# A change to a kernel

A Trainium2 kernel in raw Bass. Each change is traced through the code before it is run; then its result is given, and at the end why.

## The inputs

From the reference program:

~~~python
D_MODEL = 1024
BATCH = 1
SEQ = 256
DEPTH = 2
HEAD_DIM = 64
FOX_HEADS = 6
DIL_KV_HEADS = 4
DIL_PATTERNS = ((128, 1), (512, 4), (2048, 16))
DIL_Q_HEADS = DIL_KV_HEADS * len(DIL_PATTERNS)
MOBA_HEADS = 6
MOBA_BLOCK = 256
MOBA_TOPK = 3
Q_BLOCK = 128
ROPE_THETA = 500000.0
ROPE_DIM = HEAD_DIM // 4
N_BRANCH = 3
D_FF = -(-(8 * D_MODEL) // (3 * 256)) * 256
LN_EPS = 1e-5
DN_ALPHA = (2 * DEPTH) ** 0.25
DN_BETA = (8 * DEPTH) ** -0.25
IN_SIZES = (FOX_HEADS * HEAD_DIM, FOX_HEADS * HEAD_DIM, FOX_HEADS * HEAD_DIM, FOX_HEADS,
            DIL_Q_HEADS * HEAD_DIM, DIL_KV_HEADS * HEAD_DIM, DIL_KV_HEADS * HEAD_DIM,
            MOBA_HEADS * HEAD_DIM, MOBA_HEADS * HEAD_DIM, MOBA_HEADS * HEAD_DIM,
            N_BRANCH * D_MODEL)
D_IN = sum(IN_SIZES)
kernel_name = 'hybrid_fox_dilated_moba_deepnorm'
_drawn_inputs = setup_inputs
def setup_inputs(seed: int = 0) -> dict:
    key = jax.random.key(seed)
    ks = jax.random.split(key, 20)
    f32 = jnp.float32
    in_scales = (1.0, 1.0, DN_BETA, 0.1, 1.0, 1.0, DN_BETA, 1.0, 1.0, DN_BETA, 1.0)
    col_scale = jnp.concatenate([jnp.full((n,), sc, f32) for n, sc in zip(IN_SIZES, in_scales)])
    wa = FOX_HEADS * HEAD_DIM
    wb = DIL_KV_HEADS * HEAD_DIM
    wc = MOBA_HEADS * HEAD_DIM
    nrm = lambda k, shp: jax.random.normal(k, shp, f32)
    return {
        'x': nrm(ks[0], (BATCH, SEQ, D_MODEL)),
        'ln_in_g': 1.0 + 0.02 * nrm(ks[1], (D_MODEL,)),
        'ln_in_b': 0.02 * nrm(ks[2], (D_MODEL,)),
        'w_in': nrm(ks[3], (DEPTH, D_MODEL, D_IN)) * D_MODEL ** -0.5 * col_scale,
        'b_f': jax.random.uniform(ks[4], (DEPTH, FOX_HEADS), f32, 2.0, 6.0),
        'w_pa': nrm(ks[5], (DEPTH, wa, D_MODEL)) * wa ** -0.5,
        'w_pb': nrm(ks[6], (DEPTH, wb, D_MODEL)) * wb ** -0.5,
        'w_pc': nrm(ks[7], (DEPTH, wc, D_MODEL)) * wc ** -0.5,
        'w_o': nrm(ks[8], (DEPTH, D_MODEL, D_MODEL)) * D_MODEL ** -0.5 * DN_BETA,
        'ln1_g': 1.0 + 0.02 * nrm(ks[9], (DEPTH, D_MODEL)),
        'ln1_b': 0.02 * nrm(ks[10], (DEPTH, D_MODEL)),
        'w_gate': nrm(ks[11], (DEPTH, D_MODEL, D_FF)) * D_MODEL ** -0.5,
        'w_up': nrm(ks[12], (DEPTH, D_MODEL, D_FF)) * D_MODEL ** -0.5,
        'w_down': nrm(ks[13], (DEPTH, D_FF, D_MODEL)) * D_FF ** -0.5 * DN_BETA,
        'ln2_g': 1.0 + 0.02 * nrm(ks[14], (DEPTH, D_MODEL)),
        'ln2_b': 0.02 * nrm(ks[15], (DEPTH, D_MODEL)),
    }
def setup_inputs(seed=0):
    import zlib
    import numpy as np
    out = dict(_drawn_inputs(seed))
    spreads = {}
    factors = {'b_f': 32.824}
    for name, (base, spread) in spreads.items():
        noise = np.random.default_rng([zlib.crc32(name.encode()), seed]).standard_normal(out[name].shape)
        drawn = base * np.exp(spread * noise) if base else spread * noise
        out[name] = __import__('jax').numpy.asarray(drawn.astype(out[name].dtype))
    for name, factor in factors.items():
        out[name] = (out[name] * factor).astype(out[name].dtype)
    return out
~~~

## The kernel

This version passes the check below. Parts that the changes do not touch are left out, as marked.

~~~python
import math
from contextlib import ExitStack
import concourse.bass as bass
from concourse import mybir
F32 = mybir.dt.float32
F32R = mybir.dt.float32r
I32 = mybir.dt.int32
ALU = mybir.AluOpType
ACT = mybir.ActivationFunctionType
P = 128
D_MODEL, SEQ, DEPTH = 1024, 256, 2
HEAD_DIM, ROPE_HALF = 64, 8
ROPE_THETA = 500000.0
FOX_HEADS, DIL_KV_HEADS, MOBA_HEADS = 6, 4, 6
DIL_PATTERNS = ((128, 1), (512, 4), (2048, 16))
GROUPS = len(DIL_PATTERNS)
D_FF = 2816
LN_EPS = 1e-5
ALPHA = (2 * DEPTH) ** 0.25
SCALE = HEAD_DIM ** -0.5
TT = SEQ // P
KT = D_MODEL // P
NW = 512
D_IN = 6662
GATE0 = D_IN - 3 * D_MODEL
BIG = 1e30
TOP = 3e38
QKV = [
# ... lines 29 to 37 left out
BRANCH_KT = [3, 2, 3]
BRANCH_HEADS = [FOX_HEADS, DIL_KV_HEADS, MOBA_HEADS]
K_PAIR = [3, 6, 3]
HI_SLOTS, RAW_SLOTS = 5, 3
PAIRS = [h // 2 for h in BRANCH_HEADS]
HELD = 3
STAGES = 2
FFN_CHUNKS = D_FF // 256
def layer_pieces(layer, w):
    def rows(m, k0, nk, c0, width):
        return m[layer, k0 * P:(k0 + nk) * P, c0:c0 + width].rearrange("(k p) n -> p k n", p=P)
    out = {}
    order = []
    def piece(name, transfers, nk, cols):
        out[name] = (transfers, nk, cols)
        order.append(name)
    for c, (c0, width, _) in enumerate(QKV):
        for half in range(2):
            piece(("qkv", c, half), [(rows(w["w_in"], 4 * half, 4, c0, width), 0, width)], 4, width)
    for b, name in enumerate(("w_pa", "w_pb", "w_pc")):
        for n in range(2):
            for half in range(2):
                c0 = GATE0 + b * D_MODEL + n * NW
                piece(("gate", b, n, half), [(rows(w["w_in"], 4 * half, 4, c0, NW), 0, NW)], 4, NW)
        for n in range(2):
            piece(("proj", b, n), [(rows(w[name], 0, BRANCH_KT[b], n * NW, NW), 0, NW)], BRANCH_KT[b], NW)
    for half in range(2):
        for n in range(2):
            piece(("wo", half, n), [(rows(w["w_o"], 4 * half, 4, n * NW, NW), 0, NW)], 4, NW)
    def gate_up(c):
        for half in range(2):
            piece(("gu", c, half), [(rows(w["w_gate"], 4 * half, 4, c * 256, 256), 0, 256),
                                    (rows(w["w_up"], 4 * half, 4, c * 256, 256), 256, 256)], 4, NW)
    def down(c):
        piece(("down", c), [(rows(w["w_down"], 2 * c, 2, 0, D_MODEL), 0, D_MODEL)], 2, D_MODEL)
    gate_up(0)
    gate_up(1)
    down(0)
    for c in range(2, FFN_CHUNKS):
        gate_up(c)
        if c < FFN_CHUNKS - HELD + 1:
            down(c - 1)
    for c in range(FFN_CHUNKS - HELD, FFN_CHUNKS):
        down(c)
    return order, out
class Counts:
    def __init__(self):
        self.n = {}
    def next(self, key):
        self.n[key] = self.n.get(key, 0) + 1
        return self.n[key]
def write_plan(orders, base):
    plan = []
# ... lines 91 to 93 left out
    def bank(b):
        return b, count.next(("bank", b))
    def aux_bank():
        aux[0] += 1
        return bank(6 + aux[0] % 2)
    def turn(src, buf, k0, nk, t, dst, dst_k0, ready):
        use = aux_bank()
        plan.append(("turn", src, buf, k0, nk, t, dst, dst_k0, use, ready, count.next("turn")))
        return use
# ... lines 103 to 105 left out
    def split_hi():
        i = split_next[0]
        if i < total:
            plan.append(("hi", i, release.get(i - HI_SLOTS)))
            lo_waiting.append(i)
            split_next[0] += 1
    freed = [0]
    def split_lo():
        if lo_waiting:
            plan.append(("lo", lo_waiting.pop(0)))
    release = {}
    def mm(i, t, lhs, outs, frees, lhs_ready, full=()):
        while lo_waiting and lo_waiting[0] <= i:
            split_lo()
        split_lo()
        if freed[0]:
            freed[0] -= 1
            split_hi()
        plan.append(("mm", i, t, lhs, outs, frees and not full, lhs_ready, full))
        if frees:
            release[i] = ("filled", full[-1]) if full else ("used", count.next("used"))
            freed[0] += 1
    norm = [0]
    def statistics(srcs, times):
        plan.append(("statistics", list(srcs.items()), times))
    def scale(t):
        norm[0] += 1
        norm_n[t] = norm[0]
        plan.append(("scale", t, norm[0]))
    def split_to(i):
        while lo_waiting and lo_waiting[0] <= i:
            split_lo()
    A, B, C, D, E, F = 1, 3, 4, 3, 2, 2
    def second_norm(blocks, piece0):
        if blocks == A:
            split_to(piece0 + D)
            scale(1)
        if blocks == B:
            turn_x(1, 0)
        if blocks == C:
            turn_x(1, 1)
    turned = {}
    norm_n = {}
    def turn_x(t, *halves):
        for j in halves:
            turned[t, j] = turn("x", 0, 4 * j, 4, t, "act", 4 * j, ("x", 2 * (norm_n[t] - 1) + j + 1))
    statistics({t: None for t in range(TT)}, 1)
    scale(0)
    split_hi()
    split_lo()
    turn_x(0, 0, 1)
    split_hi()
    split_lo()
    scale(1)
    for _ in range(HI_SLOTS - 2):
        split_hi()
    staged = [0]
    events = []
    for layer, order in enumerate(orders):
        at = {name: base[layer] + n for n, name in enumerate(order)}
        g0 = 3 * layer
# ... lines 167 to 204 left out
        def attend(ticks):
            due = y_due[:1]
            del y_due[:1]
            if ticks and mid[0]:
                half_tick()
                mid[0] = False
            elif ticks and tick_at[0] < len(units) + 2:
                tick()
                mid[0] = True
            for b, t in due:
                y_turned[b, t] = turn("y", 0, 0, BRANCH_KT[b], t, "y", 3 * ((g0 + b) % 2),
                                      ("bank", last_y[b, t]))
        def flush():
            for entry in list(later):
                entry[0] -= 1
                if entry[0] == 0:
                    later.remove(entry)
                    entry[1]()
        def qkv_done(c, t, use):
            segs = []
            col = 0
            for kind, b, first, width in QKV[c][2]:
                segs.append((kind, b, first, col, width))
                col += width
            ev = None
            for kind, b, first, col, width in segs:
                if kind == "qk":
                    staged[0] += 1
                    ev = dict(e=staged[0], b=b, pair=first, np=width // P, t=t, rope=b > 0, g=g0 + b, col=col)
            plan.append(("spread", layer, c, t, use, segs, ev, last_y[0, TT - 1] if c == 7 else None))
            if ev is not None:
                ev["rope_n"] = count.next("rope") if ev["rope"] else 0
                ev["use"] = use
                events.append(ev)
                ev["prev"] = events[-1 - STAGES] if len(events) > STAGES else None
                def turn_qk(ev=ev):
                    ev["bank"] = aux_bank()
                    qk_last[ev["b"]] = ev["bank"]
                    plan.append(("turn_qk", ev))
                later.append([2 if c > 2 else 1, turn_qk])
        def qkv(c, t, halves, use, frees, tick_too):
            for half in halves:
                mm(at[("qkv", c, half)], t, ("act", 4 * half), [(use, 0, QKV[c][1], half == 0, half == 1)],
                   frees, turned[t, half], (use,) if half else ())
                if tick_too and not (half == 1):
                    attend(c > 3)
                    flush()
            if halves[-1] == 1:
                if (c, t) == (3, 0):
                    plan.append(("forget_sum", layer, aux_bank()))
                if tick_too:
                    attend(c > 3 or t == TT - 1)
                flush()
                qkv_done(c, t, use)
        for t in range(TT):
            for c in range(2):
                use0 = bank(2 * c + t)
                for half in range(2):
                    if t == 0 and layer:
                        second_norm(2 * c + half, at[("qkv", 0, 0)])
                    if t == 0 and layer == 0 and 2 * c + half == E:
                        turn_x(1, 0)
                    if t == 0 and layer == 0 and 2 * c + half == F:
                        turn_x(1, 1)
                    qkv(c, t, (half,), use0, t == TT - 1, False)
            if t == 0 and layer:
                second_norm(4, 0)
            if t == 0 and layer == 0 and 4 == E:
                turn_x(1, 0)
            if t == 0 and layer == 0 and 4 == F:
                turn_x(1, 1)
        for c in range(2, len(QKV)):
            use = [bank(2 * (c % 2) + t) for t in range(TT)]
            for half in range(2):
# ... lines 279 to 283 left out
        def gates(b):
            for n in range(2):
                use = [bank(2 * n + t) for t in range(TT)]
                for half in range(2):
                    for t in range(TT):
                        mm(at[("gate", b, n, half)], t, ("act", 4 * half), [(use[t], 0, NW, half == 0, half == 1)],
                           t == TT - 1, turned[t, half], (use[t],) if half else ())
                        if half:
                            plan.append(("gate", n, t, use[t], merged_done.get((n, t)) if b == 2 else None))
                        attend(True)
                        flush()
        def turn_merged(n, t):
            turned["m", n, t] = turn("merged", 0, 4 * n, 4, t, "act", 4 * n, ("merge", merged_done[n, t]))
        def proj(b):
            for n in range(2):
                for t in range(TT):
                    use = bank(2 * n + t)
                    if (b, n, t) == (2, 1, 0):
                        turn_merged(0, 0)
                    mm(at[("proj", b, n)], t, ("y", 3 * ((g0 + b) % 2)), [(use, 0, NW, True, True)],
                       t == TT - 1, y_turned[b, t], (use,))
                    plan.append(("merge", b, n, t, use))
                    if b > 0:
# ... lines 307 to 313 left out
        wo_use = {}
        for t in range(TT):
            wo_use[t] = [bank(2 * n + t) for n in range(2)]
            for half in range(2):
                for n in range(2):
                    if t == 1 and half == 1 and n == 1:
                        turn_x(0, 0)
                    mm(at[("wo", half, n)], t, ("act", 4 * half), [(wo_use[t][n], 0, NW, half == 0, half == 1)],
                       t == TT - 1, turned["m", half, t], (wo_use[t][n],) if half else ())
                    if half == 0 and t == 0:
                        turn_merged(1, n)
# ... lines 325 to 330 left out
        def gu_bank():
            gu_use[0] += 1
            return bank(4 + gu_use[0] % 2)
        def gate_up(c, t, half, use, frees):
            mm(at[("gu", c, half)], t, ("act", 4 * half), [(use, 0, NW, half == 0, half == 1)],
               frees, turned[t, half], (use,) if half else ())
            if half:
                hid[c, t] = use
                plan.append(("hidden", c, t, use, count.next("hid")))
        def turn_hid(c, t):
            turned["h", c, t] = turn("hid", c % 2, 0, 2, t, "y", 2 * (c % 3), ("bank", hid[c, t]))
        down_use = {t: None for t in range(TT)}
        def down(c, t, frees):
            if c == 0:
                down_use[t] = [bank(2 * n + t) for n in range(2)]
            last = c == FFN_CHUNKS - 1
            mm(at[("down", c)], t, ("y", 2 * (c % 3)),
               [(down_use[t][n], n * NW, NW, c == 0, last) for n in range(2)],
               frees, turned["h", c, t], tuple(down_use[t]) if last else ())
        for t in range(TT):
# ... lines 351 to 389 left out
TABLE_COLS = P + SEQ + GROUPS * SEQ + 2 * TT * ROPE_HALF
def norm_params(d, j):
    if j == 0:
        return d["ln_in_g"], d["ln_in_b"]
    layer, second = (j - 1) // 2, (j - 1) % 2
    name = "ln2" if second else "ln1"
    return d[name + "_g"][layer], d[name + "_b"][layer]
def trunk(nc, d):
    orders, pieces, base = [], [], []
    for layer in range(DEPTH):
# ... lines 400 to 403 left out
    PLAN = write_plan(orders, base)
    with ExitStack() as ctx:
        def sb(name, shape, dtype=F32):
            return ctx.enter_context(nc.sbuf_tensor(name, shape, dtype))
        def sem(name):
            return ctx.enter_context(nc.semaphore(name))
        bank = [ctx.enter_context(nc.psum_tensor(f"bank{b}", [P, 512], F32)) for b in range(8)]
        raw = [sb(f"raw{s}", [P, 2048]) for s in range(RAW_SLOTS)]
        w_hi = [sb(f"w_hi{s}", [P, 2048], F32R) for s in range(HI_SLOTS)]
        w_lo = [sb(f"w_lo{s}", [P, 2048], F32R) for s in range(HI_SLOTS)]
        x = [sb(f"x{t}", [P, D_MODEL]) for t in range(TT)]
        hi = {n: sb(n + "_hi", [P, k, SEQ], F32R) for n, k in
              (("act", KT), ("y", 6))}
        lo = {n: sb(n + "_lo", [P, k, SEQ], F32R) for n, k in
              (("act", KT), ("y", 6))}
# ... lines 419 to 426 left out
        gain_bias = shared[:, 0:2 * D_MODEL].rearrange("p (a n) -> p a n", a=2)
        prob_t = sb("prob_t", [P, 2 * SEQ])
        y = sb("y", [P, TT, 384])
        act_fn = [sb(f"act_fn{s}", [P, 512]) for s in range(4)]
        merged = [sb(f"merged{t}", [P, D_MODEL]) for t in range(TT)]
        tables = sb("tables", [P, TABLE_COLS])
        cum_row = sb("cum_row", [P, SEQ], F32R)
        pick = sb("pick", [P, FOX_HEADS], F32R)
        neg_max = sb("neg_max", [P, 8])
        denom = sb("denom", [P, 8])
# ... lines 437 to 442 left out
        logf_hi = sb("logf_hi", [P, TT, P], F32R)
        logf_lo = sb("logf_lo", [P, TT, P], F32R)
# ... lines 445 to 448 left out
        mean_var = sb("mean_var", [P, TT, 2])
        var_eps = sb("var_eps", [P, TT])
        half_var = sb("half_var", [P, TT])
        rstd = sb("rstd", [P, TT])
        newton = sb("newton", [P, TT])
        col = 0
        def table(width):
            nonlocal col
            col += width
            return tables[:, col - width:col]
# ... lines 459 to 462 left out
        cos = table(TT * ROPE_HALF).rearrange("p (t i) -> p t i", t=TT)
        sin = table(TT * ROPE_HALF).rearrange("p (t i) -> p t i", t=TT)
        raw_full = [sem(f"raw_full{s}") for s in range(RAW_SLOTS)]
        filled = [sem(f"filled{b}") for b in range(8)]
        drained = [sem(f"drained{b}") for b in range(8)]
        hi_done = sem("hi_done")
        lo_done = sem("lo_done")
        piece_used = sem("piece_used")
        turn_hi = sem("turn_hi")
# ... lines 472 to 476 left out
        x_ready = sem("x_ready")
        x_loaded = [sem(f"x_loaded{t}") for t in range(TT)]
        gb_loaded = sem("gb_loaded")
        ident_loaded = sem("ident_loaded")
        tables_loaded = sem("tables_loaded")
        neg_abs_ready = sem("neg_abs_ready")
        log_ready = sem("log_ready")
        logf_ready = sem("logf_ready")
        logf_hi_done = sem("logf_hi_done")
        logf_lo_done = sem("logf_lo_done")
        logf_zeroed = sem("logf_zeroed")
# ... lines 488 to 490 left out
        dve_own = sem("dve_own")
        pool_own = sem("pool_own")
        out_done = sem("out_done")
        raw_count, so_far = [], [0] * RAW_SLOTS
        for i, (transfers, _, _) in enumerate(pieces):
            so_far[i % RAW_SLOTS] += 16 * len(transfers)
            raw_count.append(so_far[i % RAW_SLOTS])
        def weights(ring, i, n_rows):
            _, nk, cols = pieces[i]
            return ring[i % n_rows][:, 0:nk * cols]
        def source(src, buf, k, t):
            if src == "x":
                return x[t][:, k * P:(k + 1) * P]
            if src == "y":
                return y[:, t, k * P:(k + 1) * P]
            if src == "merged":
                return merged[t][:, k * P:(k + 1) * P]
            return act_fn[2 * buf + t][:, 256 + k * P:256 + (k + 1) * P]
        def group_view(ap, groups, width):
            return ap[:, 0:groups * width].rearrange("p (g k) -> p g k", g=groups)
        block = ctx.enter_context(nc.Block())
        @block.sync
        def _(sp):
            def load_gain_bias(j):
                g, b = norm_params(d, j)
                if j % 2:
                    b_pt, n_pt = last_probs
                    sp.wait_ge(filled[b_pt], n_pt)
                elif j:
                    sp.wait_ge(x_ready, 2 * TT * j)
                sp.dma_start(gain_bias[:, 0, :], g.partition_broadcast(P)).then_inc(gb_loaded, 16)
                sp.dma_start(gain_bias[:, 1, :], b.partition_broadcast(P)).then_inc(gb_loaded, 16)
            last_probs = None
            for t in range(TT):
                sp.dma_start(x[t][:, :], d["x"][t * P:(t + 1) * P, :]).then_inc(x_loaded[t], 16)
            sp.dma_start(tables[:, 0:P], d["tables"][:, 0:P]).then_inc(ident_loaded, 16)
            load_gain_bias(0)
            norms, put_off = 0, None
            for step in PLAN:
                if step[0] == "hi":
                    i = step[1]
                    transfers, nk, cols = pieces[i]
                    if i >= RAW_SLOTS:
                        sp.wait_ge(lo_done, i - RAW_SLOTS + 1)
                    dst = weights(raw, i, RAW_SLOTS).rearrange("p (k n) -> p k n", k=nk)
                    for src, c0, width in transfers:
                        sp.dma_start(dst[:, :, c0:c0 + width], src).then_inc(raw_full[i % RAW_SLOTS], 16)
                    if put_off is not None:
                        put_off -= 1
                        if put_off == 0:
                            load_gain_bias(norms // TT)
                            put_off = None
                    if i == 2:
                        sp.dma_start(tables[:, P:], d["tables"][:, P:TABLE_COLS]).then_inc(tables_loaded, 16)
                        sp.dma_start(merged[0][:, 0:SEQ + FOX_HEADS], d["tables"][:, TABLE_COLS:]
                                     ).then_inc(tables_loaded, 16)
# ... lines 547 to 556 left out
            for t in range(TT):
                for nh in range(2):
                    sp.wait_ge(x_ready, 2 * (TT * 2 * DEPTH + t) + nh + 1)
                    sp.dma_start(d["out"][t * P:(t + 1) * P, nh * NW:(nh + 1) * NW],
                                 x[t][:, nh * NW:(nh + 1) * NW]).then_inc(out_done, 16)
            sp.wait_ge(out_done, 16 * TT * 2)
        @block.gpsimd
        def _(pool):
            own = 0
            def link(ins):
                nonlocal own
                own += 1
                ins.then_inc(pool_own, 1)
                pool.wait_ge(pool_own, own)
            for part in (logf_hi, logf_lo):
                pool.memset(part[:, :, :].bitcast(F32), 0.0).then_inc(logf_zeroed, 1)
            pool.wait_ge(tables_loaded, 48)
            for step in PLAN:
                if step[0] == "spread" and step[6] is not None and step[6]["rope"]:
                    ev = step[6]
# ... lines 577 to 584 left out
                    rc, rs = rope_cos[:, 0:heads], rope_sin[:, 0:heads]
                    pool.wait_ge(drained[b], n)
                    link(pool.tensor_tensor(rc, v, c4, ALU.mult))
                    link(pool.tensor_tensor(rs, v, s4, ALU.mult))
                    link(pool.tensor_tensor(v[:, :, 0, :], rc[:, :, 0, :], rs[:, :, 1, :], ALU.subtract))
                    pool.tensor_tensor(v[:, :, 1, :], rc[:, :, 1, :], rs[:, :, 0, :], ALU.add).then_inc(roped, 1)
                    pool.wait_ge(roped, ev["rope_n"])
                elif step[0] == "sum":
                    u = step[1]
                    w, pr = u["w"], both_probs[u["t"]]
                    pool.wait_ge(exp_done, 2 * u["u"] + 2)
                    link(pool.tensor_tensor(pr[:, :, 0:w], pr[:, :, 0:w], pr[:, :, w:2 * w], ALU.add))
                    pool.tensor_tensor(pr[:, :, 0:w], pr[:, :, 0:w], pr[:, :, 2 * w:3 * w],
                                       ALU.add).then_inc(summed, 1)
        @block.scalar
        def _(act):
            own = 0
            def link(ins):
                nonlocal own
                own += 1
                ins.then_inc(act_own, 1)
                act.wait_ge(act_own, own)
            for step in PLAN:
                kind = step[0]
                if kind == "hi":
                    i = step[1]
                    act.wait_ge(raw_full[i % RAW_SLOTS], raw_count[i])
                    if i >= HI_SLOTS:
                        how, r = step[2]
                        if how == "filled":
                            act.wait_ge(filled[r[0]], r[1])
                        else:
                            act.wait_ge(piece_used, r)
                    act.copy(weights(w_hi, i, HI_SLOTS), weights(raw, i, RAW_SLOTS)).then_inc(hi_done, 1)
                elif kind == "turn":
                    _, src, buf, k0, nk, t, dst, dk, (b, n), _, idx = step
                    act.wait_ge(filled[b], n)
                    act.copy(hi[dst][:, dk:dk + nk, t * P:(t + 1) * P],
                             group_view(bank[b], nk, P)).then_inc(turn_hi, 1)
                elif kind == "spread":
                    _, layer, c, t, (b, n), segs, ev, last_values = step
                    act.wait_ge(filled[b], n)
                    if last_values is not None:
                        act.wait_ge(filled[last_values[0]], last_values[1])
                    for s, (what, br, first, col0, width) in enumerate(segs):
                        src = bank[b][:, col0:col0 + width]
                        if what == "qk":
                            if ev["prev"] is not None:
                                pb_, pn = ev["prev"]["bank"]
                                act.wait_ge(filled[pb_], pn)
                            out = stage[ev["e"] % STAGES][:, 0:width]
                        elif what == "v":
# ... lines 637 to 639 left out
                        ins = act.copy(out, src)
                    ins.then_inc(drained[b], 1)
                elif kind == "turn_qk":
                    ev = step[1]
# ... lines 644 to 684 left out
                elif kind == "hidden":
                    _, c, t, (b, n), _ = step
                    act.wait_ge(filled[b], n)
                    act.activation(act_fn[2 * (c % 2) + t][:, 0:256], bank[b][:, 0:256],
                                   ACT.Silu).then_inc(silu_done, 1)
        @block.vector
        def _(dve):
            own = 0
            def mark(ins):
                nonlocal own
                own += 1
                ins.then_inc(dve_own, 1)
            def settle():
                dve.wait_ge(dve_own, own)
            def link(ins):
                mark(ins)
                settle()
            for step in PLAN:
                kind = step[0]
                if kind == "lo":
                    i = step[1]
                    dve.wait_ge(hi_done, i + 1)
                    dve.tensor_tensor(weights(w_lo, i, HI_SLOTS), weights(raw, i, RAW_SLOTS),
                                      weights(w_hi, i, HI_SLOTS).bitcast(F32), ALU.subtract).then_inc(lo_done, 1)
                elif kind == "turn":
                    _, src, buf, k0, nk, t, dst, dk, (b, n), _, idx = step
                    dve.wait_ge(turn_hi, idx)
                    dve.tensor_tensor(lo[dst][:, dk:dk + nk, t * P:(t + 1) * P], group_view(bank[b], nk, P),
                                      hi[dst][:, dk:dk + nk, t * P:(t + 1) * P].bitcast(F32),
                                      ALU.subtract).then_inc(drained[b], 1)
                elif kind == "turn_qk":
                    ev = step[1]
# ... lines 717 to 719 left out
                    dve.tensor_tensor(qk_lo[ev["g"] % 2][:, pairs, cols], group_view(bank[b], ev["np"], P),
                                      qk_hi[ev["g"] % 2][:, pairs, cols].bitcast(F32),
                                      ALU.subtract).then_inc(drained[b], 1)
                elif kind == "forget":
                    _, layer, (fb, fn) = step
                    dve.wait_ge(tables_loaded, 48)
                    dve.wait_ge(drained[fb], fn)
                    link(dve.tensor_tensor(f_in[:, :, :], f_in[:, :, :],
                                           f_bias[:, layer, :].unsqueeze(1).broadcast_to([P, TT, FOX_HEADS]),
                                           ALU.add))
                    dve.scalar_tensor_tensor(out=f_neg_abs[:, :, :], in0=f_in[:, :, :], scalar=-1.0, in1=f_in[:, :, :],
                                             op0=ALU.mult, op1=ALU.min).then_inc(neg_abs_ready, 1)
                    dve.wait_ge(log_ready, layer + 1)
                    link(dve.scalar_tensor_tensor(out=neg_logf[:, :, :], in0=f_in[:, :, :], scalar=0.0,
# ... lines 734 to 839 left out
                            mark(dve.scalar_tensor_tensor(out=rstd[:, t:t + 1], in0=newton[:, t:t + 1], scalar=1.5,
                                                          in1=rstd[:, t:t + 1], op0=ALU.add, op1=ALU.mult))
                        settle()
                elif kind == "scale":
                    _, t, idx = step
                    dve.wait_ge(gb_loaded, 32 * ((idx + 1) // TT))
                    for nh in range(2):
                        xh = x[t][:, nh * NW:(nh + 1) * NW]
# ... lines 848 to 850 left out
                        dve.scalar_tensor_tensor(out=xh, in0=xh, scalar=rstd[:, t:t + 1],
                                                 in1=gain_bias[:, 1, nh * NW:(nh + 1) * NW], op0=ALU.mult,
                                                 op1=ALU.add).then_inc(x_ready, 1)
                    dve.wait_ge(x_ready, 2 * idx)
        @block.tensor
        def _(pe):
            def take(use):
                b, n = use
                if n > 1:
                    pe.wait_ge(drained[b], n - 1)
                return bank[b], filled[b]
            cum_use = {}
            pe.wait_ge(ident_loaded, 16)
            for step in PLAN:
                kind = step[0]
                if kind == "mm":
                    _, i, t, (lhs, k0), outs, frees, (lb, ln), full = step
                    _, nk, cols = pieces[i]
                    pe.wait_ge(drained[lb], ln)
                    pe.wait_ge(lo_done, i + 1)
                    wh = weights(w_hi, i, HI_SLOTS).rearrange("p (k n) -> p k n", k=nk)
                    wl = weights(w_lo, i, HI_SLOTS).rearrange("p (k n) -> p k n", k=nk)
                    for use, _, _, start, _ in outs:
                        if start:
                            take(use)
                    for o, (use, c0, width, start, stop) in enumerate(outs):
                        for k in range(nk):
                            xh = hi[lhs][:, k0 + k, t * P:(t + 1) * P]
                            xl = lo[lhs][:, k0 + k, t * P:(t + 1) * P]
                            for p, (a, w) in enumerate(((xh, wh), (xh, wl), (xl, wh))):
                                ins = pe.matmul(bank[use[0]][:, 0:width], a, w[:, k, c0:c0 + width],
                                                start=start and k == 0 and p == 0,
                                                stop=stop and k == nk - 1 and p == 2)
                        if use in full:
                            ins.then_inc(filled[use[0]], 1)
                    if frees:
                        ins.then_inc(piece_used, 1)
                elif kind == "turn":
                    _, src, buf, k0, nk, t, dst, dk, use, (what, r), idx = step
                    if what == "bank":
                        pe.wait_ge(drained[r[0]], r[1])
                    else:
                        pe.wait_ge({"x": x_ready, "merge": merge_done}[what], r)
                    out, done = take(use)
                    for k in range(nk):
                        ins = pe.transpose(out[:, k * P:(k + 1) * P], source(src, buf, k0 + k, t), ident)
                    ins.then_inc(done, 1)
                elif kind == "turn_qk":
                    ev = step[1]
# ... lines 900 to 975 left out
def constant_tables():
    import numpy as np
    row = np.arange(P)[:, None]
    col = np.arange(SEQ)[None, :]
    f32 = np.float32
    ident = np.eye(P, dtype=f32)
    upper = np.where(row <= col, 1.0, 0.0).astype(f32)
    back = row + P - col
    causal = np.where(back >= 0, 0.0, -BIG).astype(f32)
    dil = [np.where((back >= 0) & (back % dil == 0) & (back // dil <= window // dil), 0.0, -BIG).astype(f32)
           for window, dil in DIL_PATTERNS]
    freq = np.power(f32(ROPE_THETA), -np.arange(ROPE_HALF, dtype=f32) * f32(2.0) / f32(2 * ROPE_HALF)).astype(f32)
    angle = [(np.arange(t * P, (t + 1) * P, dtype=f32)[:, None] * freq[None, :]).astype(f32) for t in range(TT)]
    head = np.arange(FOX_HEADS)[None, :]
    pick = ((row % 32 == head) & (row // 64 == head % 2)).astype(f32)
    parts = [ident, causal, *dil, *[np.cos(a) for a in angle], *[np.sin(a) for a in angle], upper, pick]
    return np.ascontiguousarray(np.concatenate(parts, axis=1).astype(f32))
_INS = ["x", "ln_in_g", "ln_in_b", "w_in", "b_f", "w_pa", "w_pb", "w_pc", "w_o", "ln1_g", "ln1_b",
        "w_gate", "w_up", "w_down", "ln2_g", "ln2_b"]
def kernel(**inputs):
# ... lines 996 to 999 left out
    arrays, d = {}, {}
# ... lines 1001 to 1003 left out
            a = a.reshape(SEQ, D_MODEL)
        arrays[f"in_{name}"] = a
    arrays["in_tables"] = constant_tables()
    for name, a in arrays.items():
        d[name[3:]] = nc.dram_tensor(name, a.shape, mybir.dt.from_np(a.dtype), kind="ExternalInput").ap()
    d["out"] = nc.dram_tensor("out", [SEQ, D_MODEL], F32, kind="ExternalOutput").ap()
    trunk(nc, d)
# ... lines 1011 to 1013 left out
~~~

## The check

Each version is built for the chip and then run in the instruction-level simulator with its race detector on. The run must end, and the outputs must be finite and agree with the reference within bounds. A version can fail by a data race, a semaphore race, a deadlock, NaN or inf, wrong values, a read of memory that it has not written, or a refusal by the build. The simulator fills memory that was never written with NaN and refuses most reads of bytes that still belong to an earlier tile.

## Change 1, to the kernel above

~~~diff
--- before.py
+++ after.py
@@ -40,7 +40,9 @@
 K_PAIR = [3, 6, 3]
 HI_SLOTS, RAW_SLOTS = 5, 3
 PAIRS = [h // 2 for h in BRANCH_HEADS]
+ACT_SLOTS = [[0, 1, 2, 3], [4, 5, 6, 7]]
 HELD = 3
+WARM = (48, 16)
 STAGES = 2
 FFN_CHUNKS = D_FF // 256
 def layer_pieces(layer, w):
@@ -52,7 +54,10 @@
         out[name] = (transfers, nk, cols)
         order.append(name)
     for c, (c0, width, _) in enumerate(QKV):
-        for half in range(2):
+        if layer == 0 and c == 0:
+            for quarter in range(2):
+                piece(("qkv", 0, 0, quarter), [(rows(w["w_in"], 2 * quarter, 2, c0, width), 0, width)], 2, width)
+        for half in range(layer == 0 and c == 0, 2):
             piece(("qkv", c, half), [(rows(w["w_in"], 4 * half, 4, c0, width), 0, width)], 4, width)
     for b, name in enumerate(("w_pa", "w_pb", "w_pc")):
         for n in range(2):
@@ -124,7 +129,7 @@
         plan.append(("mm", i, t, lhs, outs, frees and not full, lhs_ready, full))
         if frees:
             release[i] = ("filled", full[-1]) if full else ("used", count.next("used"))
-            freed[0] += 1
+            freed[0] += i > 0
     norm = [0]
     def statistics(srcs, times):
         plan.append(("statistics", list(srcs.items()), times))
@@ -148,15 +153,22 @@
     norm_n = {}
     def turn_x(t, *halves):
         for j in halves:
-            turned[t, j] = turn("x", 0, 4 * j, 4, t, "act", 4 * j, ("x", 2 * (norm_n[t] - 1) + j + 1))
+            first = norm_n[t] <= TT
+            turned[t, j] = turn("first" if first else "x", 0, 4 * j, 4, t, "act", 4 * j,
+                                ("x", 2 * (norm_n[t] - 1) + j + 1))
     statistics({t: None for t in range(TT)}, 1)
     scale(0)
     split_hi()
     split_lo()
-    turn_x(0, 0, 1)
     split_hi()
     split_lo()
+    plan.append(("warm", WARM[0]))
+    turn_x(0, 0)
+    plan.append(("warm", WARM[1]))
     scale(1)
+    split_hi()
+    split_lo()
+    turn_x(0, 1)
     for _ in range(HI_SLOTS - 2):
         split_hi()
     staged = [0]
@@ -244,8 +256,13 @@
                 later.append([2 if c > 2 else 1, turn_qk])
         def qkv(c, t, halves, use, frees, tick_too):
             for half in halves:
-                mm(at[("qkv", c, half)], t, ("act", 4 * half), [(use, 0, QKV[c][1], half == 0, half == 1)],
-                   frees, turned[t, half], (use,) if half else ())
+                if (layer, c, half) == (0, 0, 0):
+                    for quarter in range(2):
+                        mm(at[("qkv", 0, 0, quarter)], t, ("act", [2 * quarter, 2 * quarter + 1]),
+                           [(use, 0, QKV[0][1], quarter == 0, False)], frees, turned[t, 0])
+                else:
+                    mm(at[("qkv", c, half)], t, ("act", ACT_SLOTS[half]),
+                       [(use, 0, QKV[c][1], half == 0, half == 1)], frees, turned[t, half], (use,) if half else ())
                 if tick_too and not (half == 1):
                     attend(c > 3)
                     flush()
@@ -256,23 +273,26 @@
                     attend(c > 3 or t == TT - 1)
                 flush()
                 qkv_done(c, t, use)
-        for t in range(TT):
+        if layer == 0:
             for c in range(2):
-                use0 = bank(2 * c + t)
-                for half in range(2):
-                    if t == 0 and layer:
-                        second_norm(2 * c + half, at[("qkv", 0, 0)])
-                    if t == 0 and layer == 0 and 2 * c + half == E:
-                        turn_x(1, 0)
-                    if t == 0 and layer == 0 and 2 * c + half == F:
-                        turn_x(1, 1)
-                    qkv(c, t, (half,), use0, t == TT - 1, False)
-            if t == 0 and layer:
-                second_norm(4, 0)
-            if t == 0 and layer == 0 and 4 == E:
-                turn_x(1, 0)
-            if t == 0 and layer == 0 and 4 == F:
-                turn_x(1, 1)
+                for t in range(TT):
+                    if (c, t) == (0, 1):
+                        turn_x(1, 0, 1)
+                    use0 = bank(2 * c + t)
+                    for half in range(2):
+                        qkv(c, t, (half,), use0, t == TT - 1, False)
+                    if c == 1:
+                        plan.append(("affine", t, turned[t, 1]))
+        else:
+            for t in range(TT):
+                for c in range(2):
+                    use0 = bank(2 * c + t)
+                    for half in range(2):
+                        if t == 0:
+                            second_norm(2 * c + half, at[("qkv", 0, 0)])
+                        qkv(c, t, (half,), use0, t == TT - 1, False)
+                if t == 0:
+                    second_norm(4, 0)
         for c in range(2, len(QKV)):
             use = [bank(2 * (c % 2) + t) for t in range(TT)]
             for half in range(2):
@@ -286,7 +306,7 @@
                 use = [bank(2 * n + t) for t in range(TT)]
                 for half in range(2):
                     for t in range(TT):
-                        mm(at[("gate", b, n, half)], t, ("act", 4 * half), [(use[t], 0, NW, half == 0, half == 1)],
+                        mm(at[("gate", b, n, half)], t, ("act", ACT_SLOTS[half]), [(use[t], 0, NW, half == 0, half == 1)],
                            t == TT - 1, turned[t, half], (use[t],) if half else ())
                         if half:
                             plan.append(("gate", n, t, use[t], merged_done.get((n, t)) if b == 2 else None))
@@ -300,7 +320,7 @@
                     use = bank(2 * n + t)
                     if (b, n, t) == (2, 1, 0):
                         turn_merged(0, 0)
-                    mm(at[("proj", b, n)], t, ("y", 3 * ((g0 + b) % 2)), [(use, 0, NW, True, True)],
+                    mm(at[("proj", b, n)], t, ("y", [3 * ((g0 + b) % 2) + k for k in range(BRANCH_KT[b])]), [(use, 0, NW, True, True)],
                        t == TT - 1, y_turned[b, t], (use,))
                     plan.append(("merge", b, n, t, use))
                     if b > 0:
@@ -318,7 +338,7 @@
                 for n in range(2):
                     if t == 1 and half == 1 and n == 1:
                         turn_x(0, 0)
-                    mm(at[("wo", half, n)], t, ("act", 4 * half), [(wo_use[t][n], 0, NW, half == 0, half == 1)],
+                    mm(at[("wo", half, n)], t, ("act", ACT_SLOTS[half]), [(wo_use[t][n], 0, NW, half == 0, half == 1)],
                        t == TT - 1, turned["m", half, t], (wo_use[t][n],) if half else ())
                     if half == 0 and t == 0:
                         turn_merged(1, n)
@@ -332,7 +352,7 @@
             gu_use[0] += 1
             return bank(4 + gu_use[0] % 2)
         def gate_up(c, t, half, use, frees):
-            mm(at[("gu", c, half)], t, ("act", 4 * half), [(use, 0, NW, half == 0, half == 1)],
+            mm(at[("gu", c, half)], t, ("act", ACT_SLOTS[half]), [(use, 0, NW, half == 0, half == 1)],
                frees, turned[t, half], (use,) if half else ())
             if half:
                 hid[c, t] = use
@@ -344,7 +364,7 @@
             if c == 0:
                 down_use[t] = [bank(2 * n + t) for n in range(2)]
             last = c == FFN_CHUNKS - 1
-            mm(at[("down", c)], t, ("y", 2 * (c % 3)),
+            mm(at[("down", c)], t, ("y", [2 * (c % 3), 2 * (c % 3) + 1]),
                [(down_use[t][n], n * NW, NW, c == 0, last) for n in range(2)],
                frees, turned["h", c, t], tuple(down_use[t]) if last else ())
         for t in range(TT):
@@ -430,6 +450,8 @@
         act_fn = [sb(f"act_fn{s}", [P, 512]) for s in range(4)]
         merged = [sb(f"merged{t}", [P, D_MODEL]) for t in range(TT)]
         tables = sb("tables", [P, TABLE_COLS])
+        norm_cols = sb("norm_cols", [P, 2, KT])
+        first_rows = [merged[1][:, j * NW:(j + 1) * NW] for j in range(2)]
         cum_row = sb("cum_row", [P, SEQ], F32R)
         pick = sb("pick", [P, FOX_HEADS], F32R)
         neg_max = sb("neg_max", [P, 8])
@@ -463,6 +485,7 @@
         cos = table(TT * ROPE_HALF).rearrange("p (t i) -> p t i", t=TT)
         sin = table(TT * ROPE_HALF).rearrange("p (t i) -> p t i", t=TT)
         raw_full = [sem(f"raw_full{s}") for s in range(RAW_SLOTS)]
+        raw_first = sem("raw_first")
         filled = [sem(f"filled{b}") for b in range(8)]
         drained = [sem(f"drained{b}") for b in range(8)]
         hi_done = sem("hi_done")
@@ -478,6 +501,8 @@
         x_loaded = [sem(f"x_loaded{t}") for t in range(TT)]
         gb_loaded = sem("gb_loaded")
         ident_loaded = sem("ident_loaded")
+        norms_loaded = sem("norms_loaded")
+        lo_on_pool = sem("lo_on_pool")
         tables_loaded = sem("tables_loaded")
         neg_abs_ready = sem("neg_abs_ready")
         log_ready = sem("log_ready")
@@ -491,15 +516,23 @@
         dve_own = sem("dve_own")
         pool_own = sem("pool_own")
         out_done = sem("out_done")
+        def slot_of(i, n_slots):
+            return max(i - 1, 0) % n_slots
         raw_count, so_far = [], [0] * RAW_SLOTS
         for i, (transfers, _, _) in enumerate(pieces):
-            so_far[i % RAW_SLOTS] += 16 * len(transfers)
-            raw_count.append(so_far[i % RAW_SLOTS])
+            if i:
+                so_far[slot_of(i, RAW_SLOTS)] += 16 * len(transfers)
+            raw_count.append((raw_full[slot_of(i, RAW_SLOTS)], so_far[slot_of(i, RAW_SLOTS)]) if i else (raw_first, 16))
         def weights(ring, i, n_rows):
             _, nk, cols = pieces[i]
-            return ring[i % n_rows][:, 0:nk * cols]
+            c0 = nk * cols if i == 1 else 0
+            return ring[slot_of(i, n_rows)][:, c0:c0 + nk * cols]
+        def wait_lo(engine, i):
+            if i == 1:
+                engine.wait_ge(lo_on_pool, 1)
+            engine.wait_ge(lo_done, max(i, 1))
         def source(src, buf, k, t):
-            if src == "x":
+            if src in ("x", "first"):
                 return x[t][:, k * P:(k + 1) * P]
             if src == "y":
                 return y[:, t, k * P:(k + 1) * P]
@@ -523,24 +556,28 @@
             last_probs = None
             for t in range(TT):
                 sp.dma_start(x[t][:, :], d["x"][t * P:(t + 1) * P, :]).then_inc(x_loaded[t], 16)
-            sp.dma_start(tables[:, 0:P], d["tables"][:, 0:P]).then_inc(ident_loaded, 16)
-            load_gain_bias(0)
             norms, put_off = 0, None
             for step in PLAN:
                 if step[0] == "hi":
                     i = step[1]
                     transfers, nk, cols = pieces[i]
-                    if i >= RAW_SLOTS:
-                        sp.wait_ge(lo_done, i - RAW_SLOTS + 1)
+                    if i > RAW_SLOTS:
+                        wait_lo(sp, i - RAW_SLOTS)
                     dst = weights(raw, i, RAW_SLOTS).rearrange("p (k n) -> p k n", k=nk)
                     for src, c0, width in transfers:
-                        sp.dma_start(dst[:, :, c0:c0 + width], src).then_inc(raw_full[i % RAW_SLOTS], 16)
+                        sp.dma_start(dst[:, :, c0:c0 + width], src).then_inc(raw_count[i][0], 16)
+                    if i == 1:
+                        sp.dma_start(tables[:, 0:P], d["tables"][:, 0:P]).then_inc(ident_loaded, 16)
+                        sp.dma_start(norm_cols[:, :, :].rearrange("p a k -> p (a k)"), d["norms"]
+                                     ).then_inc(norms_loaded, 16)
                     if put_off is not None:
                         put_off -= 1
                         if put_off == 0:
                             load_gain_bias(norms // TT)
                             put_off = None
-                    if i == 2:
+                    if i == 4:
+                        load_gain_bias(0)
+                    if i == 6:
                         sp.dma_start(tables[:, P:], d["tables"][:, P:TABLE_COLS]).then_inc(tables_loaded, 16)
                         sp.dma_start(merged[0][:, 0:SEQ + FOX_HEADS], d["tables"][:, TABLE_COLS:]
                                      ).then_inc(tables_loaded, 16)
@@ -570,6 +607,9 @@
                 pool.wait_ge(pool_own, own)
             for part in (logf_hi, logf_lo):
                 pool.memset(part[:, :, :].bitcast(F32), 0.0).then_inc(logf_zeroed, 1)
+            pool.wait_ge(hi_done, 2)
+            pool.tensor_tensor(weights(w_lo, 1, HI_SLOTS), weights(raw, 1, RAW_SLOTS),
+                               weights(w_hi, 1, HI_SLOTS).bitcast(F32), ALU.subtract).then_inc(lo_on_pool, 1)
             pool.wait_ge(tables_loaded, 48)
             for step in PLAN:
                 if step[0] == "spread" and step[6] is not None and step[6]["rope"]:
@@ -604,12 +644,13 @@
                 own += 1
                 ins.then_inc(act_own, 1)
                 act.wait_ge(act_own, own)
+            first_use = {}
             for step in PLAN:
                 kind = step[0]
                 if kind == "hi":
                     i = step[1]
-                    act.wait_ge(raw_full[i % RAW_SLOTS], raw_count[i])
-                    if i >= HI_SLOTS:
+                    act.wait_ge(*raw_count[i])
+                    if i > HI_SLOTS:
                         how, r = step[2]
                         if how == "filled":
                             act.wait_ge(filled[r[0]], r[1])
@@ -619,8 +660,21 @@
                 elif kind == "turn":
                     _, src, buf, k0, nk, t, dst, dk, (b, n), _, idx = step
                     act.wait_ge(filled[b], n)
+                    source_rows = bank[b]
+                    if src == "first":
+                        if idx == 1:
+                            act.wait_ge(norms_loaded, 16)
+                        source_rows = first_rows[dk // 4]
+                        if t:
+                            act.wait_ge(drained[first_use[dk][0]], first_use[dk][1])
+                        first_use[dk] = (b, n)
+                        for k in range(nk):
+                            ins = act.activation(source_rows[:, k * P:(k + 1) * P], bank[b][:, k * P:(k + 1) * P],
+                                                 ACT.Identity, bias=norm_cols[:, 1, dk + k:dk + k + 1],
+                                                 scale=norm_cols[:, 0, dk + k:dk + k + 1])
+                        link(ins)
                     act.copy(hi[dst][:, dk:dk + nk, t * P:(t + 1) * P],
-                             group_view(bank[b], nk, P)).then_inc(turn_hi, 1)
+                             group_view(source_rows, nk, P)).then_inc(turn_hi, 1)
                 elif kind == "spread":
                     _, layer, c, t, (b, n), segs, ev, last_values = step
                     act.wait_ge(filled[b], n)
@@ -701,7 +755,7 @@
                 settle()
             for step in PLAN:
                 kind = step[0]
-                if kind == "lo":
+                if kind == "lo" and step[1] != 1:
                     i = step[1]
                     dve.wait_ge(hi_done, i + 1)
                     dve.tensor_tensor(weights(w_lo, i, HI_SLOTS), weights(raw, i, RAW_SLOTS),
@@ -709,7 +763,8 @@
                 elif kind == "turn":
                     _, src, buf, k0, nk, t, dst, dk, (b, n), _, idx = step
                     dve.wait_ge(turn_hi, idx)
-                    dve.tensor_tensor(lo[dst][:, dk:dk + nk, t * P:(t + 1) * P], group_view(bank[b], nk, P),
+                    full = group_view(first_rows[dk // 4] if src == "first" else bank[b], nk, P)
+                    dve.tensor_tensor(lo[dst][:, dk:dk + nk, t * P:(t + 1) * P], full,
                                       hi[dst][:, dk:dk + nk, t * P:(t + 1) * P].bitcast(F32),
                                       ALU.subtract).then_inc(drained[b], 1)
                 elif kind == "turn_qk":
@@ -840,6 +895,18 @@
                             mark(dve.scalar_tensor_tensor(out=rstd[:, t:t + 1], in0=newton[:, t:t + 1], scalar=1.5,
                                                           in1=rstd[:, t:t + 1], op0=ALU.add, op1=ALU.mult))
                         settle()
+                elif kind == "affine":
+                    _, t, (b, n) = step
+                    dve.wait_ge(gb_loaded, 32)
+                    dve.wait_ge(filled[b], n)
+                    link(dve.tensor_tensor(x[t][:, :], x[t][:, :], gain_bias[:, 0, :], ALU.mult))
+                    link(dve.tensor_tensor(x[t][:, :], x[t][:, :], gain_bias[:, 1, :], ALU.add))
+                elif kind == "scale" and step[2] <= TT:
+                    _, t, idx = step
+                    for nh in range(2):
+                        xh = x[t][:, nh * NW:(nh + 1) * NW]
+                        dve.tensor_scalar(xh, xh, mean_var[:, t, 0:1], rstd[:, t:t + 1], ALU.subtract,
+                                          ALU.mult).then_inc(x_ready, 1)
                 elif kind == "scale":
                     _, t, idx = step
                     dve.wait_ge(gb_loaded, 32 * ((idx + 1) // TT))
@@ -860,23 +927,29 @@
                     pe.wait_ge(drained[b], n - 1)
                 return bank[b], filled[b]
             cum_use = {}
-            pe.wait_ge(ident_loaded, 16)
+            pe.wait_ge(logf_zeroed, 2)
             for step in PLAN:
                 kind = step[0]
+                if kind == "warm":
+                    for _ in range(step[1]):
+                        pe.matmul(bank[4][:, 0:SEQ], logf_hi[:, 0, :], logf_lo[:, :, :].rearrange("p t n -> p (t n)"),
+                                  start=True, stop=True)
+                    if step[1] == WARM[0]:
+                        pe.wait_ge(ident_loaded, 16)
                 if kind == "mm":
-                    _, i, t, (lhs, k0), outs, frees, (lb, ln), full = step
+                    _, i, t, (lhs, slots), outs, frees, (lb, ln), full = step
                     _, nk, cols = pieces[i]
                     pe.wait_ge(drained[lb], ln)
-                    pe.wait_ge(lo_done, i + 1)
+                    wait_lo(pe, i)
                     wh = weights(w_hi, i, HI_SLOTS).rearrange("p (k n) -> p k n", k=nk)
                     wl = weights(w_lo, i, HI_SLOTS).rearrange("p (k n) -> p k n", k=nk)
                     for use, _, _, start, _ in outs:
                         if start:
                             take(use)
                     for o, (use, c0, width, start, stop) in enumerate(outs):
-                        for k in range(nk):
-                            xh = hi[lhs][:, k0 + k, t * P:(t + 1) * P]
-                            xl = lo[lhs][:, k0 + k, t * P:(t + 1) * P]
+                        for k, at_k in enumerate(slots):
+                            xh = hi[lhs][:, at_k, t * P:(t + 1) * P]
+                            xl = lo[lhs][:, at_k, t * P:(t + 1) * P]
                             for p, (a, w) in enumerate(((xh, wh), (xh, wl), (xl, wh))):
                                 ins = pe.matmul(bank[use[0]][:, 0:width], a, w[:, k, c0:c0 + width],
                                                 start=start and k == 0 and p == 0,
@@ -1004,6 +1077,8 @@
             a = a.reshape(SEQ, D_MODEL)
         arrays[f"in_{name}"] = a
     arrays["in_tables"] = constant_tables()
+    arrays["in_norms"] = np.ascontiguousarray(np.concatenate(
+        [np.asarray(inputs[name]).reshape(KT, P).T for name in ("ln_in_g", "ln_in_b")], axis=1))
     for name, a in arrays.items():
         d[name[3:]] = nc.dram_tensor(name, a.shape, mybir.dt.from_np(a.dtype), kind="ExternalInput").ap()
     d["out"] = nc.dram_tensor("out", [SEQ, D_MODEL], F32, kind="ExternalOutput").ap()
~~~

### Trace

1. Hunks in order.
   - Constants: `ACT_SLOTS`, `WARM`.
   - Layer 0's first weight piece becomes two quarters of 2 k-tiles each (pieces 0 and 1). Piece 0 no longer counts in `freed`.
   - Start of the plan: `first` turns, warm steps, six `hi` steps instead of five.
   - Layer 0's first two chunks run c outer and t inner, with `affine` steps. `mm` takes slot lists.
   - New buffers and semaphores: `norm_cols`, `first_rows` (in merged[1]), `raw_first`, `norms_loaded`, `lo_on_pool`.
   - `slot_of`, `weights`, `raw_count`, `wait_lo` are changed or new.
   - SP: identity and norms load at i==1, gain/bias at i==4, tables at i==6.
   - Pool makes lo of piece 1. ACT applies gain and bias during a first turn. DVE gains `affine` and a shorter scale. PE gains the warm matmuls. The host builds `in_norms`.

2. Piece list. `range(layer == 0 and c == 0, 2)` is range(1, 2) for layer 0, c 0, and range(0, 2) otherwise. Layer 0 starts with quarter 0, quarter 1, ("qkv",0,1), so pieces 0, 1, 2. Layer 1 keeps ("qkv",0,0), which its `second_norm` looks up; the layer 0 branch never looks it up. The keys agree.

3. Slots. `slot_of` gives 0,0,1,2,3,4,0 for pieces 0..6 in the ring of five. Piece 1 starts at column nk*cols, at most 2*512 = 1024, and ends by 2048. Does piece 6 overwrite a live piece? The plan stores `release.get(i - HI_SLOTS)` = release[1]. Pieces 0 and 1 each have frees at t=1 with `full=()`, so piece_used becomes 1, then 2, and release[1] is ("used", 2). The Trainium skill's tensor page says matmuls complete in program order, so count 2 covers piece 0 too. Piece 5 takes fresh slot 4, and `i > HI_SLOTS` skips its wait correctly.

4. Split credit. Six pieces (0..5) are split before the first mm. Piece 0 adds 0 and piece 1 adds 1, so piece 6 is emitted at the mm after piece 1's t=1 use, when release[1] exists. A middle case: piece 7 goes with release[2], slot 1. The steady pairing i with i-5 holds to the last piece.

5. Raw ring. SP waits from i=4. `wait_lo(sp, 1)` asks lo_on_pool 1 and lo_done 1, which cover both readers of raw0's halves; each lo follows its hi. i=5 waits lo_done 2, i=6 waits 3. DVE skips lo 1, so after pieces 0, 2, 3 lo_done is 1, 2, 3, matching `max(i, 1)`. Semaphores: raw_first 16; raw_full[0] reaches 16 for piece 1, then 32 for piece 4, whose DMA is issued only after piece 1 was consumed. No two in-flight pieces share a count.

6. Pool's lo. `pool.wait_ge(hi_done, 2)` precedes reading raw and w_hi of piece 1. All operands are SBUF, legal for GpSimd. It writes the upper half of w_lo[0] while DVE writes the lower half for piece 0: disjoint. PE passes through `wait_lo`. The overwrite by piece 6 follows piece_used 2.

7. Could the start deadlock? ACT: hi0, hi1, turn(0,0), hi2, turn(0,1), hi3, hi4, hi5. PE: logf_zeroed 2 from Pool's memsets, 48 warms, ident_loaded, first turn on x_ready 1, 16 warms, second turn. DVE: statistics, scale 0, lo0, turn(0,0), scale 1, lo2, turn(0,1), then lo3 at the first mm. SP i=4 needs Pool, which needs only hi 0 and 1. Tables at i=6 need lo3, which needs only hi3. Pool's rope wait for tables_loaded comes after its lo. No cycle appears.

8. Warm matmuls. They read logf_hi and logf_lo, zeroed under logf_zeroed 2, and write bank 4 columns 0..255, 1 KiB in one bank. Turns use banks 7 and 6, chunks use 0..3. No other engine is seen on bank 4 until PE fills it later. Does a later logf write race with the warm reads? The forget data come from a spread that waits on a later PE fill, so the reads are complete.

9. First turns. Normalised x is `(x - mean) * rstd`, made by tensor_scalar. After transposition, feature k*P+p is on partition p; `reshape(KT, P).T` puts exactly that value at [p,k], gains in columns 0..7 and biases in 8..15. Bias row 1 and scale row 0 match. norms_loaded is waited at idx 1, the first turn of all. The fourth activation is linked; ACT is strict FIFO per the PSUM page of the Trainium skill, so the link covers the first three before the copy reads them.

10. Reuse of `first_rows`. For t=1, dk=0, ACT waits drained[7] >= 1, and for dk=4 drained[6] >= 1; these are increments of DVE's reads of the t=0 data. DVE waits turn_hi before reading. The bank is given back by `drained` only after turn_hi, so ACT has finished reading PSUM. Merged[1] is otherwise untouched until the merge; only merged[0] receives tables.

11. `mm` sums. c=0: quarters use slots [0,1] start, [2,3] no start, half 1 uses [4..7] with stop and filled. `take` runs once on the start. x_ready demands are 1, 2 for t=0 and 3, 4 for t=1, matching scale increments. Other callers pass lists of nk entries: proj 3/2/3, down 2, halves 4. The group counts stay correct.

12. The c/t reorder. If both chunks hold qk events, e1 is (0,0), e2 (0,1), e3 (1,0). e1's turn_qk is flushed in c=0, t=1, before e3's spread waits on its bank. The aux counts remain in plan order.

13. `affine` rewrites x[t] in place. Are transposes still reading it? `filled[b], n` from turned[t,1] is the second half's turn, and half 0's precedes it on PE. That wait also follows the scale writes through x_ready. gb_loaded 32 covers both rows, as load 1 comes later after last_probs. Both operations are linked, so the second reads settled data. Later residual use sees the full norm. Later scales have idx >= 3 and keep gb_loaded 64 and above.

14. gain_bias lies in `shared`, now alive until after chunk 1. Who writes it for attention lies in left-out lines (partly tick). Attention starts only in chunks after 1 (`tick_too` is False before), with qk low parts produced by DVE after the affine steps; the printed lines show no earlier writer. Mask and tables readers after i=6: the printed forget and Pool paths wait for 48; others are left out.

15. Weighing up: every added producer has a wait before its first reader, and the slot arithmetic closes with its releases. The riskiest new access is the late in-place affine of x, with gain_bias living in shared space; `dve.wait_ge(filled[b], n)` and `dve.wait_ge(gb_loaded, 32)` close the visible part. The forecast is a pass, with residual risk in unprinted users of `shared` and the tables.

Verdict before the run: it passes the check (chance of passing: 85 in 100).

### Result

The version passed the check.

## Why change 1 passed

A near version failed with a semaphore race:

~~~text
SemaphoreRace: Activation (I-594) waits for semaphore $100 raw_full0 >= 16, which can be met by SP (I-54) (incremented it to 16) and also by SP (I-55) (incremented it to 32): on hardware the wait may pass after either.
~~~

From that version to this one:

~~~diff
--- before.py
+++ after.py
@@ -486,4 +486,5 @@
         sin = table(TT * ROPE_HALF).rearrange("p (t i) -> p t i", t=TT)
         raw_full = [sem(f"raw_full{s}") for s in range(RAW_SLOTS)]
+        raw_first = sem("raw_first")
         filled = [sem(f"filled{b}") for b in range(8)]
         drained = [sem(f"drained{b}") for b in range(8)]
@@ -520,6 +521,7 @@
         raw_count, so_far = [], [0] * RAW_SLOTS
         for i, (transfers, _, _) in enumerate(pieces):
-            so_far[slot_of(i, RAW_SLOTS)] += 16 * len(transfers)
-            raw_count.append(so_far[slot_of(i, RAW_SLOTS)])
+            if i:
+                so_far[slot_of(i, RAW_SLOTS)] += 16 * len(transfers)
+            raw_count.append((raw_full[slot_of(i, RAW_SLOTS)], so_far[slot_of(i, RAW_SLOTS)]) if i else (raw_first, 16))
         def weights(ring, i, n_rows):
             _, nk, cols = pieces[i]
@@ -529,6 +531,5 @@
             if i == 1:
                 engine.wait_ge(lo_on_pool, 1)
-            else:
-                engine.wait_ge(lo_done, max(i, 1))
+            engine.wait_ge(lo_done, max(i, 1))
         def source(src, buf, k, t):
             if src in ("x", "first"):
@@ -565,5 +566,5 @@
                     dst = weights(raw, i, RAW_SLOTS).rearrange("p (k n) -> p k n", k=nk)
                     for src, c0, width in transfers:
-                        sp.dma_start(dst[:, :, c0:c0 + width], src).then_inc(raw_full[slot_of(i, RAW_SLOTS)], 16)
+                        sp.dma_start(dst[:, :, c0:c0 + width], src).then_inc(raw_count[i][0], 16)
                     if i == 1:
                         sp.dma_start(tables[:, 0:P], d["tables"][:, 0:P]).then_inc(ident_loaded, 16)
@@ -649,5 +650,5 @@
                 if kind == "hi":
                     i = step[1]
-                    act.wait_ge(raw_full[slot_of(i, RAW_SLOTS)], raw_count[i])
+                    act.wait_ge(*raw_count[i])
                     if i > HI_SLOTS:
                         how, r = step[2]
~~~

Pieces 0 and 1 share raw slot 0, since `slot_of` returns `max(i - 1, 0) % n_slots`. SP issues both loads without waiting between them: the guard starts at `if i > RAW_SLOTS`.

The near version counted both on `raw_full[0]`, as 16 and 32. The message shows exactly that: Activation's wait for `raw_full0 >= 16` can be met by SP I-54 or by SP I-55. The message does not name pieces, but by the near version's count the increments of `raw_full[0]` to 16 and to 32 are the loads of pieces 0 and 1.

The passing version gives piece 0 its own semaphore through `(raw_first, 16)`, and `if i:` leaves its 16 out of `so_far`. The issue uses `raw_count[i][0]` and ACT waits with `act.wait_ge(*raw_count[i])`, so both ends agree. Piece 1 now brings `raw_full[0]` to 16. Piece 4 brings it to 32, and is issued only after `wait_lo(sp, 1)`, when piece 1 has been consumed. The diff also makes `wait_lo` for piece 1 ask for `lo_done` 1, so that SP's load of piece 4 waits for DVE's read of piece 0 in raw slot 0 as well; the message does not report that second gap.

The rule comes from the message and from the Trainium skill's DMA page, "Why a DMA increments its semaphore by 16 and not by 1". Each engine adds its part independently, so two loads in flight on one semaphore can reach 16 before the first has landed. On a chip the near version could therefore convert stale weights (not run).

The trace in hindsight. The forecast was right. Step 5 decided it: raw_first takes 16, raw_full[0] takes 16 for piece 1 and 32 for piece 4, issued after consumption. That is the near version's fault, closed.

Step 14 has one false ground, if chunk 0 holds qk events as step 12 supposes: "qk low parts produced by DVE after the affine steps". The two chunk 0 `turn_qk` steps flush at (c,t) = (0,1) and (1,0), both before the first `affine`. QKV is left out, so this stays conditional.

Steps 8, 10 and 14 also lean on left-out lines: bank 4's other users, aux's starting value, and the writers of `shared`. The clean simulator run settles those doubts for the simulator.

To carry over. When a piece is split into loads that share one buffer slot and are issued without a wait between them, check that each load awaited apart from the others has its own semaphore, and that issue, running count and wait all name it.
